# Early staging of the first w_out blocks in the idle w_lo slots, with the weight loads and splits around it reordered

A Trainium2 kernel in raw Bass, reviewed for correctness before it was run.

## The reference

~~~python
import jax, jax.numpy as jnp
from jax import lax
import numpy as np
D_MODEL = 1024
BATCH = 1
SEQ = 1024
DEPTH = 1
DEC_BATCH = 8
DEC_SEQ = 1
PAST_LEN = 8192
PAGE_SIZE = 128
N_META = 16
RET_HEADS = 4
RET_HEAD_DIM = 128
RET_W = RET_HEADS * RET_HEAD_DIM
CONV_CH = D_MODEL - RET_W
CONV_WIDTH = 31
CHUNK = 128
ROPE_BASE = 10000.0
D_FF = ((8 * D_MODEL // 3 + 255) // 256) * 256
IN_COLS = 4 * RET_W + 2 * CONV_CH
EPS = 1e-6
kernel_name = "hymba_retnet_conformer_decode_step"
def rms_norm(x, w):
    x32 = x.astype(jnp.float32)
    y = x32 * lax.rsqrt(jnp.mean(x32 * x32, axis=-1, keepdims=True) + EPS)
    return (y * w.astype(jnp.float32)).astype(x.dtype)
def log_gammas():
    return jnp.log(1.0 - 2.0 ** (-5.0 - jnp.arange(RET_HEADS, dtype=jnp.float32)))
def rotary(x, pos):
    half = RET_HEAD_DIM // 2
    inv = 1.0 / (ROPE_BASE ** jnp.linspace(0.0, 1.0, half, dtype=jnp.float32))
    ang = pos.astype(jnp.float32)[:, None] * inv[None, :]
    cos = jnp.cos(ang)[None, :, None, :]
    sin = jnp.sin(ang)[None, :, None, :]
    x1, x2 = x[..., :half], x[..., half:]
    return jnp.concatenate([x1 * cos - x2 * sin, x1 * sin + x2 * cos], axis=-1)
def retention_chunkwise(q, k, v):
    B, L, H, Dh = q.shape
    pad = CHUNK - N_META
    padf = lambda t: jnp.pad(t, ((0, 0), (pad, 0), (0, 0), (0, 0)))
    Lp = L + pad
    nc = Lp // CHUNK
    qc = padf(q).reshape(B, nc, CHUNK, H, Dh)
    kc = padf(k).reshape(B, nc, CHUNK, H, Dh)
    vc = padf(v).reshape(B, nc, CHUNK, H, Dh)
    lg = log_gammas()
    idx = jnp.arange(CHUNK, dtype=jnp.float32)
    diff = idx[:, None] - idx[None, :]
    mask = jnp.where(diff[None] >= 0, jnp.exp(lg[:, None, None] * jnp.maximum(diff, 0.0)[None]), 0.0)
    dec_end = jnp.exp(lg[:, None] * (CHUNK - 1 - idx)[None, :])
    dec_start = jnp.exp(lg[:, None] * (idx + 1.0)[None, :])
    chunk_dec = jnp.exp(lg * CHUNK)
    scores = jnp.einsum('bnihd,bnjhd->bnhij', qc, kc) * mask[None, None]
    o_intra = jnp.einsum('bnhij,bnjhe->bnihe', scores, vc)
    kv = jnp.einsum('bnjhd,bnjhe->bnhde', kc * dec_end.T[None, None, :, :, None], vc)
    def step(R, kv_n):
        return chunk_dec[None, :, None, None] * R + kv_n, R
    R_final, R_prev = lax.scan(step, jnp.zeros((B, H, Dh, Dh), jnp.float32), jnp.moveaxis(kv, 1, 0))
    R_prev = jnp.moveaxis(R_prev, 0, 1)
    o_inter = jnp.einsum('bnihd,bnhde->bnihe', qc, R_prev) * dec_start.T[None, None, :, :, None]
    o = (o_intra + o_inter).reshape(B, Lp, H, Dh)[:, pad:]
    return o, R_final
def retention_recurrent(q, k, v, S0):
    g = jnp.exp(log_gammas())[None, :, None, None]
    def step(S, qkv):
        q_t, k_t, v_t = qkv
        S = g * S + jnp.einsum('bhd,bhe->bhde', k_t, v_t)
        return S, jnp.einsum('bhd,bhde->bhe', q_t, S)
    S, o = lax.scan(step, S0, (jnp.moveaxis(q, 1, 0), jnp.moveaxis(k, 1, 0), jnp.moveaxis(v, 1, 0)))
    return jnp.moveaxis(o, 0, 1), S
def conformer_conv(a, b, buf, conv_w, conv_b, ln_g, ln_b):
    u = a * jax.nn.sigmoid(b)
    cat = jnp.concatenate([buf.astype(u.dtype), u], axis=1)
    y = lax.conv_general_dilated(cat, conv_w[:, None, :].astype(u.dtype), window_strides=(1,),
                                 padding='VALID', dimension_numbers=('NWC', 'WIO', 'NWC'),
                                 feature_group_count=CONV_CH) + conv_b
    new_buf = cat[:, -(CONV_WIDTH - 1):]
    y32 = y.astype(jnp.float32)
    mu = jnp.mean(y32, axis=-1, keepdims=True)
    var = jnp.mean(jnp.square(y32 - mu), axis=-1, keepdims=True)
    yn = (y32 - mu) * lax.rsqrt(var + EPS) * ln_g.astype(jnp.float32) + ln_b.astype(jnp.float32)
    return jax.nn.silu(yn).astype(a.dtype), new_buf
def layer(h, pos, ret_state, conv_buf, n_mix_pre, n_mix_post, n_ffn_pre, n_ffn_post,
          w_in, conv_w, conv_b, ln_g, ln_b, w_out, w_ffn_in, w_ffn_out):
    B, T, _ = h.shape
    xn = rms_norm(h, n_mix_pre)
    proj = xn @ w_in
    q, k, v, g, a, b = jnp.split(proj, [RET_W, 2 * RET_W, 3 * RET_W, 4 * RET_W, 4 * RET_W + CONV_CH], axis=-1)
    heads = lambda t: t.astype(jnp.float32).reshape(B, T, RET_HEADS, RET_HEAD_DIM)
    qh = rotary(heads(q), pos)
    kh = rotary(heads(k), pos) * (RET_HEAD_DIM ** -0.5)
    vh = heads(v)
    if ret_state is None:
        o, new_ret = retention_chunkwise(qh, kh, vh)
    else:
        o, new_ret = retention_recurrent(qh, kh, vh, ret_state.astype(jnp.float32))
    o = o * lax.rsqrt(jnp.mean(o * o, axis=-1, keepdims=True) + EPS)
    ret_out = (o.reshape(B, T, RET_W) * jax.nn.silu(g.astype(jnp.float32))).astype(h.dtype)
    conv_out, new_buf = conformer_conv(a, b, conv_buf, conv_w, conv_b, ln_g, ln_b)
    mix = jnp.concatenate([ret_out, conv_out], axis=-1) @ w_out
    h = h + rms_norm(mix, n_mix_post)
    xf = rms_norm(h, n_ffn_pre)
    gate, up = jnp.split(xf @ w_ffn_in, [D_FF], axis=-1)
    h = h + rms_norm((jax.nn.silu(gate) * up) @ w_ffn_out, n_ffn_post)
    return h, new_ret, new_buf
def setup_inputs(seed: int = 0) -> dict:
    key = jax.random.key(seed)
    ks = jax.random.split(key, 20)
    f32 = jnp.float32
    nrm = lambda k, shape, s: jax.random.normal(k, shape, f32) * s
    gain = lambda k: 1.0 + nrm(k, (DEPTH, D_MODEL), 0.05)
    return {
        "x_prompt": nrm(ks[0], (BATCH, SEQ, D_MODEL), 1.0),
        "x_sample": nrm(ks[1], (DEC_BATCH, DEC_SEQ, D_MODEL), 1.0),
        "state_ret": nrm(ks[2], (DEPTH, DEC_BATCH, RET_HEADS, RET_HEAD_DIM, RET_HEAD_DIM), 0.1),
        "state_conv": nrm(ks[3], (DEPTH, DEC_BATCH, CONV_WIDTH - 1, CONV_CH), 0.5),
        "meta_tokens": nrm(ks[4], (N_META, D_MODEL), 1.0),
        "norm_mix_pre": gain(ks[5]),
        "norm_mix_post": gain(ks[6]),
        "norm_ffn_pre": gain(ks[7]),
        "norm_ffn_post": gain(ks[8]),
        "w_in": nrm(ks[9], (DEPTH, D_MODEL, IN_COLS), D_MODEL ** -0.5),
        "conv_w": nrm(ks[10], (DEPTH, CONV_WIDTH, CONV_CH), CONV_WIDTH ** -0.5),
        "conv_b": nrm(ks[11], (DEPTH, CONV_CH), 0.02),
        "conv_ln_g": 1.0 + nrm(ks[12], (DEPTH, CONV_CH), 0.05),
        "conv_ln_b": nrm(ks[13], (DEPTH, CONV_CH), 0.02),
        "w_out": nrm(ks[14], (DEPTH, RET_W + CONV_CH, D_MODEL), (RET_W + CONV_CH) ** -0.5),
        "w_ffn_in": nrm(ks[15], (DEPTH, D_MODEL, 2 * D_FF), D_MODEL ** -0.5),
        "w_ffn_out": nrm(ks[16], (DEPTH, D_FF, D_MODEL), D_FF ** -0.5),
    }
def reference(x_prompt, x_sample, state_ret, state_conv, meta_tokens, norm_mix_pre, norm_mix_post,
              norm_ffn_pre, norm_ffn_post, w_in, conv_w, conv_b, conv_ln_g, conv_ln_b, w_out,
              w_ffn_in, w_ffn_out):
    B = x_prompt.shape[0]
    meta = jnp.broadcast_to(meta_tokens.astype(x_prompt.dtype)[None], (B, N_META, D_MODEL))
    hp = jnp.concatenate([meta, x_prompt], axis=1)
    pos_p = jnp.arange(SEQ + N_META)
    hs = x_sample
    pos_s = PAST_LEN + jnp.arange(x_sample.shape[1])
    ret_p_list, conv_p_list, ret_s_list, conv_s_list = [], [], [], []
    for l in range(DEPTH):
        lw = (norm_mix_pre[l], norm_mix_post[l], norm_ffn_pre[l], norm_ffn_post[l], w_in[l], conv_w[l],
              conv_b[l], conv_ln_g[l], conv_ln_b[l], w_out[l], w_ffn_in[l], w_ffn_out[l])
        zero_buf = jnp.zeros((B, CONV_WIDTH - 1, CONV_CH), hp.dtype)
        hp, r_p, c_p = layer(hp, pos_p, None, zero_buf, *lw)
        hs, r_s, c_s = layer(hs, pos_s, state_ret[l], state_conv[l], *lw)
        ret_p_list.append(r_p); conv_p_list.append(c_p)
        ret_s_list.append(r_s); conv_s_list.append(c_s)
    y_prompt = hp[:, N_META:]
    y_sample = hs
    ret_prompt = jnp.stack(ret_p_list)
    conv_prompt = jnp.stack(conv_p_list)
    ret_sample = jnp.stack(ret_s_list)
    conv_sample = jnp.stack(conv_s_list)
    return (y_prompt, y_sample, ret_prompt, conv_prompt, ret_sample, conv_sample)
_drawn_inputs = setup_inputs
def setup_inputs(seed=0):
    import zlib
    import numpy as np
    out = dict(_drawn_inputs(seed))
    spreads = {}
    factors = {'conv_ln_b': 4.899}
    for name, (base, spread) in spreads.items():
        noise = np.random.default_rng([zlib.crc32(name.encode()), seed]).standard_normal(out[name].shape)
        drawn = base * np.exp(spread * noise) if base else spread * noise
        out[name] = __import__('jax').numpy.asarray(drawn.astype(out[name].dtype))
    for name, factor in factors.items():
        out[name] = (out[name] * factor).astype(out[name].dtype)
    return out
~~~

## The kernel before

This version passed the check below.

Parts that the change does not touch are left out, as marked.

~~~python
from contextlib import ExitStack
import concourse.bass as bass
from concourse import mybir
ALU = mybir.AluOpType
ACT = mybir.ActivationFunctionType
AX_X = mybir.AxisListType.X
F32 = mybir.dt.float32
F32R = mybir.dt.float32r
P = 128
D = 1024
SEQ = 1024
META = 16
NS = 8
H = 4
DH = 128
RW = H * DH
CC = D - RW
CT = CC // P
CW = 31
DFF = 2816
KT = D // P
EPS = 1e-6
PAST = 8192
ROPE_BASE = 10000.0
T_IN = META + SEQ + NS
T_OUT = SEQ + NS
TILES = SEQ // P
IN_CHUNKS = [(0, 350), (350, 350), (700, T_IN - 700)]
QG_CHUNKS = [(META, 350 - META)] + IN_CHUNKS[1:]
MIX_TILES = [(0, 3), (3, 6), (6, TILES)]
OUT_CHUNKS = [(0, 3 * P), (3 * P, 3 * P), (6 * P, T_OUT - 6 * P)]
UPAD = CW - 1
UCOLS = UPAD + T_IN
NG = DFF // (2 * P)
SLOTS = 4
FRAW = 3
HALF = T_OUT // 2
SUBW = (2 * P, HALF - 2 * P)
X1W = SUBW[1] // 2
MIX_RING = 4
RING = 7
AHEAD = 6
MIX_AHEAD = 3
CATCH_UP = {7: (10, 11), 8: (12, 13), 9: (14, 15), 10: (16,), 11: (17,), 12: (18,), 13: (19,)}
QUAD = HALF // 2
DOWN_P = (0, 1, 3, 2, 4, 6, 5)
DOWN_QUADRANT = ((0, 0), (1, 0), (0, 1), (1, 1), (1, 1), (0, 0), (1, 0))
DOWN_ACT = (0, 2, 3, 1, 0, 1, 2)
ACT_COUNT = (1, 4, 3, 2, 5, 7, 6)
ACC_LAST = 28 * (NG - 1)
FIRST_JOBS = ((0, 0), (1, 0), (0, 1), (1, 1), (0, 2), (1, 2))
N_IN = 24
N_OUT = 8
TAPS = (CT - 1) * CW
OUT_TILES = [(i * P, P) for i in range(TILES)] + [(SEQ, NS)]
MIX_PRODUCTS = {8: (-7, -6, -5), 9: (-4, -3), 10: (-2, -1)}
OPERAND = (0, 4, 2, 3, 5, 1, 6)
LAST_ORDER = (5, 7, 3, 4, 6, 1, 8, 0, 2)
DOWN_ORDER = (2, 1, 0)
DOWN_CHUNKS = ((0, 2 * P), (2 * P, HALF - P), (HALF + P, HALF - P))
Y_STEPS = (9, 12, 15, 17, 19, 21, 23)
Y_PAIRS = (0, 1, 0, 1, 0, 1, 0, 2, 1)
GAIN_PAIRS = {7: 3, 8: 2}
LEADS = 2
C_DECEND, C_DECMETA, C_EPS = 128, 132, 136
N_TAB = 140
def gammas():
    return [1.0 - 2.0 ** (-5.0 - h) for h in range(H)]
def build(nc, x_prompt, x_sample, state_ret, state_conv, meta, n_mix_pre, n_mix_post, n_ffn_pre,
# ... lines 70 to 73 left out
    with ctx:
        def at(name, shape, off, dt=F32):
            return nc.alloc_sbuf_tensor_at(name, shape, dt, offset=off)
        def sem(name):
            return ctx.enter_context(nc.semaphore(name))
        A = (nc.sbuf_base + 31) // 32 * 32
        half_in, half_out = KT * T_IN * 4, KT * T_OUT * 4
        B = A + 2 * half_in
        C = B + 2 * half_in
        CTAIL = C + SLOTS * 4096 + SLOTS * 8192
        DD = CTAIL + SLOTS * 4096
# ... lines 85 to 87 left out
        x1 = at("x1", [P, 2, 2, 28, X1W], A, F32R)
        x1_f = at("x1_f", [P, 2, 2, 28, X1W], A)
        e_s1, e_s2, e_s3, e_sg = [at(n, [P, HALF], A + 56 * SUBW[1] * 4 + i * (HALF * 4 + 16))
                                  for i, n in enumerate(("e_s1", "e_s2", "e_s3", "e_sg"))]
        o_last = at("o_last", [P, 9, D], A)
        x_st = at("x_st", [P, 9, D], B)
        xs_st = at("xs_st", [P, 3, D], B + 9 * 4096)
        tile_b = T_IN * 4
        qT = at("qT", [P, H, T_IN], B)
        kT = at("kT", [P, H, T_IN], B + 4 * tile_b)
        vT = at("vT", [P, H, T_IN], B + 8 * tile_b)
        gT = at("gT", [P, H, T_IN], B + 12 * tile_b)
        rope = at("rope", [P, 2, T_IN], B + 12 * tile_b)
        swp = at("swp", [P, 2, 350], B + 14 * tile_b)
        rc = at("rc", [P, 2, 350], B + 15 * tile_b)
        junk0 = at("junk0", [P, D], B + 15 * tile_b)
        mixT = at("mixT", [P, SLOTS, T_OUT], B + 4 * tile_b)
        f_first = at("f_first", [P, 2, D], B + 4 * tile_b + SLOTS * T_OUT * 4)
        t_first = at("t_first", [P, 3, D // 2], B + 4 * tile_b + SLOTS * T_OUT * 4 + 2 * 4096)
        ffn_acc = at("ffn_acc", [P, KT, T_OUT], B + 4 * tile_b)
        h = [at(f"h_ring{i}", [P, D], B + 4096 * i) for i in range(3)]
        x_a = at("x_a", [P, 8, P], B + 3 * 4096)
        act_hi = at("act_hi", [P, 4, HALF], B, F32R)
        act_lo = at("act_lo", [P, 4, HALF], B + 2 * T_OUT * 4, F32R)
        x0_hi = at("x0_hi", [P, 28, SUBW[0]], B + 12 * tile_b, F32R)
        x0_junk = at("x0_junk", [P, 28, SUBW[0]], B + 12 * tile_b)
        h_sc = at("h_sc", [P, D], C + 3 * 4096)
        raw = at("raw", [P, SLOTS, D], C)
        state_sb = at("state_sb", [P, H, NS, DH], C)
        w_hi = at("w_hi", [P, SLOTS, D], C + SLOTS * 4096, F32R)
        w_lo = at("w_lo", [P, SLOTS, D], C + SLOTS * 4096 + SLOTS * 4096, F32R)
        q_spread = at("q_spread", [P, H * NS, H * NS], C + SLOTS * 4096 + SLOTS * 4096 + 3 * 4096)
        f_raw = at("f_raw", [P, FRAW, D], C + 4 * 4096)
        f_sum = at("f_sum", [P, 2, D // 2], C + 7 * 4096)
        x_diff_t = at("x_diff", [P, HALF], C + 28 * SUBW[0] * 4 - (2 * half_in - 12 * tile_b))
        x_side_t = at("x_side", [P, HALF], C + 28 * SUBW[0] * 4 - (2 * half_in - 12 * tile_b) + HALF * 4 + 16)
        x_diff, x_side = x_diff_t[:, :], x_side_t[:, :]
        x0_lo = at("x0_lo", [P, 28, SUBW[0]], CTAIL, F32R)
        x0_sum = at("x0_sum", [P, 28, SUBW[0]], CTAIL)
        keep = CTAIL + 28 * SUBW[0] * 4
        gain_mp = at("gain_mp", [P, D], keep)
        gain_fp = at("gain_fp", [P, D], keep + 4096)
        m_sc = at("m_sc", [P, D], keep + 8192)
        ring_at = [C + (8 + i) * 4096 for i in range(4)] + [keep + i * 4096 for i in range(3)]
        w_ring = [at(f"w_ring{i}", [P, 2, D // 2], o, F32R) for i, o in enumerate(ring_at)]
        fx_hi = [at(f"fx_hi{f}", [P, D], ring_at[2 * f], F32R) for f in range(2)]
        fx_lo = [at(f"fx_lo{f}", [P, D], ring_at[2 * f + 1], F32R) for f in range(2)]
        h_fin = [at(f"h_fin{t}", [P, D], A + 4096 * (9 + t) if t < 5 else B + 12 * tile_b + 4096 * (t - 5))
                 for t in range(9)]
        g_last = at("g_last", [P, D], B + 12 * tile_b + 4 * 4096)
        g_diag = at("g_diag", [P, KT, P], B + 12 * tile_b + 6 * 4096)
        sq_last = at("sq_last", [P, D], B + 12 * tile_b + 5 * 4096)
        mask = at("mask", [P, H, P], CTAIL)
        R = at("R", [P, 2, H, DH], CTAIL + 2048)
        ST = at("ST", [P, 2, H, P], CTAIL + 6144)
        sqj = at("sqj", [P, H, DH], CTAIL + 10240)
        kcol = at("kcol", [P, H, NS], CTAIL + 12288)
        v_s = at("v_s", [NS, H, DH], CTAIL + 14336)
        gain_pre = at("gain_pre", [P, D], CTAIL + 2048)
        sconv = at("sconv", [4 * (CW - 1), 2, CC], CTAIL + 6144)
        sprod = at("sprod", [P, CT, NS, CW - 1], CTAIL + 10240)
        cwrows = at("cwrows", [CW + 3, CC], CTAIL + 14080)
        tapp = at("tapp", [P, 2, SEQ], CTAIL + 6144)
# ... lines 151 to 167 left out
        ps = ctx.enter_context(nc.psum_tensor("ps", [P, 8, 512], F32))
# ... lines 169 to 174 left out
        s_cwT, s_cw, s_scT, s_sp = (sem(n) for n in (
            "convw_transposed", "convw_copied", "sconv_transposed", "sample_conv_products"))
        raw_in = [sem(f"raw_in{r}") for r in range(SLOTS)]
        s_whi, s_wlo = sem("w_hi_done"), sem("w_lo_done")
        s_job = sem("in_job_done")
        s_ab, s_t1, s_vg = sem("ab_evacuated"), sem("qk_times_cos"), sem("vg_evacuated")
        s_glu, s_sw, s_rot = sem("glu_done"), sem("qk_swapped"), sem("qk_rotated")
# ... lines 182 to 195 left out
        s_yT, s_bn, s_lvar, s_lrstd, s_nm, s_yn, s_ynT, s_cs, s_chi, s_clo = (sem(n) for n in (
            "y_transposed", "bn_stats_and_aggr", "ln_var", "ln_rstd", "ln_shift", "y_normed",
            "yn_transposed", "conv_out", "conv_hi", "conv_lo"))
        s_state = [sem(f"state_in_then_out{i}") for i in range(H)]
        s_os, s_qsp, s_ossq, s_osvar, s_osr, s_osn, s_osb, s_osg, s_oshi, s_oslo = (
            sem(n) for n in ("os_done", "sample_q_spread", "os_sumsq", "os_var", "os_rstd", "os_normed", "os_back", "os_gated",
                             "os_hi", "os_lo"))
# ... lines 203 to 224 left out
        h_scr = nc.dram_tensor("h_scratch", [T_OUT, D], F32, kind="Internal").ap()
        v_scr = nc.dram_tensor("v_scratch", [NS, RW], F32, kind="Internal").ap()
# ... lines 227 to 312 left out
        CREDIT_AB = 6
# ... lines 314 to 336 left out
        def _(sp):
# ... lines 338 to 344 left out
            w_in_v = w_in[0].rearrange("(k p) n -> p k n", p=P)
            w_out_v = w_out[0].rearrange("(k p) n -> p k n", p=P)
            w_gu_v = w_ffn_in[0].rearrange("(k p) n -> p k n", p=P)
            def load_unit(r, cols, done):
                sp.wait_ge(s_wlo, done)
                sp.dma_start(raw[:, r, :].rearrange("p (k n) -> p k n", k=KT), cols).then_inc(raw_in[r], 16)
            def load_ab(un):
                c0 = 4 * RW + un % 2 * CC + un // 2 * P
                load_unit(un % SLOTS, w_in_v[:, :, c0:c0 + P], un + 1)
            load_ab(0)
            load_x(4)
# ... lines 356 to 362 left out
            sp.dma_start(sconv[:, :, :], state_conv[0].rearrange("(j b) w c -> (b w) j c", j=2)).then_inc(s_misc, 16)
            load_ab(2)
            load_ab(3)
            sp.dma_start(rope[:, :, :], tab_rope.rearrange("a p n -> p a n")).then_inc(s_tab2, 16)
            sp.dma_start(mask[:, :, :], tab_mask.rearrange("p (a n) -> p a n", a=H)).then_inc(s_tab2, 16)
            sp.dma_start(conv_sample[0, :, 0:CW - 2, :], state_conv[0, :, 1:CW - 1, :]).then_inc(s_csout, 16)
            for un in range(SLOTS, 2 * SLOTS):
                load_ab(un)
            with sp.Fori(2, 6) as g:
                for r in range(SLOTS):
                    sp.wait_ge(s_wlo, SLOTS * g + r + 1)
                    sp.dma_start(raw[:, r, :].rearrange("p (k n) -> p k n", k=KT),
                                 w_in_v[:, :, bass.ds((g - 2) * RW + r * P, P)]).then_inc(raw_in[r], 16)
            sp.wait_ge(s_wlo, SLOTS + N_IN)
            for i in range(H):
                sp.dma_start(state_sb[:, i], state_ret[0, :, i].rearrange("b d e -> d b e")).then_inc(s_state[i], 16)
            sp.wait_ge(s_vs, 1)
            sp.dma_start(v_scr[:, :], v_s[:, :, :].rearrange("p a n -> p (a n)")).then_inc(s_vout, 16)
            sp.wait_ge(s_smc, 2)
            sp.dma_start(conv_prompt[0, 0], last_u).then_inc(s_cpout, 16)
            sp.dma_start(conv_sample[0, :, CW - 2, :], new_u).then_inc(s_csout, 16)
            sp.wait_ge(s_vout, 16)
            for b in range(NS):
                if b < 2:
                    sp.wait_ge(s_ptap, CW - 1)
                else:
                    sp.wait_ge(s_vbd, b - 1)
                sp.dma_start(v_rows[:, b % 2, :], v_scr[b:b + 1, :].to_broadcast([P, RW])).then_inc(s_vb[b % 2], 16)
            sp.wait_ge(s_vbd, NS)
            for i in range(H):
                sp.dma_start(ret_sample[0, :, i].rearrange("b d e -> d b e"), state_sb[:, i]).then_inc(s_state[i], 16)
            for r in range(SLOTS):
                sp.wait_ge(s_state[r], 32)
                sp.wait_ge(s_os, r + 1)
                load_unit(r, w_out_v[:, :, r * P:(r + 1) * P], N_IN + r + 1)
            sp.wait_ge(s_R, TILES + 1)
            sp.dma_start(ret_prompt[0, 0].rearrange("h d e -> d h e"), R[:, TILES % 2]).then_inc(s_rp, 16)
            for r in range(SLOTS):
                load_unit(r, w_out_v[:, :, (SLOTS + r) * P:(SLOTS + r + 1) * P], N_IN + SLOTS + r + 1)
            sp.wait_ge(s_kv, TILES + 1)
            for up in range(2):
                sp.dma_start(f_first[:, up, :].rearrange("p (k n) -> p k n", k=KT),
                             w_gu_v[:, :, up * DFF:up * DFF + P]).then_inc(fraw_in[up], 16)
            sp.wait_ge(s_clo, len(MIX_TILES) + 1)
            sp.wait_ge(s_rlo, len(MIX_TILES))
            sp.wait_ge(s_oslo, 1)
            sp.wait_ge(s_rp, 16)
            sp.dma_start(gain_mp[:, :], n_mix_post[0:1, :].to_broadcast([P, D])).then_inc(s_gains, 16)
            sp.dma_start(gain_fp[:, :], n_ffn_pre[0:1, :].to_broadcast([P, D])).then_inc(s_gains, 16)
            def load_h(t):
                c0, n = OUT_TILES[t]
                src = x_prompt[0, c0:c0 + n, :] if t < TILES else x_sample[:, 0, :]
                sp.dma_start(h[t % 3][0:n, :], src).then_inc(s_h_in[t % 3], 16)
            def load_gate_up(slot, g, e, up):
                sp.dma_start(f_raw[:, slot, :].rearrange("p (k n) -> p k n", k=KT),
                             w_gu_v[:, :, bass.ds(g * (2 * P) + (e * P + up * DFF), P)]).then_inc(fraw_in[slot], 16)
            def load_down(slot, g, e):
                sp.dma_start(f_raw[:, slot, :],
                             w_ffn_out[0, bass.ds(g * (2 * P) + e * P, P), :]).then_inc(fraw_in[slot], 16)
            def load_down_half(slot, g, mh):
                sp.dma_start(f_raw[:, slot, :].rearrange("p (e n) -> p e n", e=2),
                             w_ffn_out[0, bass.ds(g * (2 * P), 2 * P), mh * (D // 2):(mh + 1) * (D // 2)].rearrange(
                                 "(e p) n -> p e n", p=P)).then_inc(fraw_in[slot], 16)
            for t in range(3):
                load_h(t)
            for t in range(9):
                c0, n = OUT_TILES[t]
                sp.wait_ge(s_h, t + 1)
                sp.dma_start(h_scr[c0:c0 + n, :], h[t % 3][0:n, :]).then_inc(s_spill[t % 3], 16)
                if 1 <= t and t + 2 < 9:
# ... lines 433 to 489 left out
            for i in range(H):
                sp.wait_ge(s_state[i], 32)
            sp.wait_ge(s_cpout, 16)
            sp.wait_ge(s_csout, 32)
        @block.gpsimd
        def _(pool):
# ... lines 496 to 502 left out
            for t in range(9):
                n = rows_of(t)
                power(st[0:n, 20 + t:21 + t], st[0:n, 10 + t:11 + t], s_var, t + 1, s_rstd)
                if t == 3:
                    pool.wait_ge(s_whi, 1)
                    g.tensor_tensor(w_lo[:, 0, :], raw[:, 0, :], w_hi[:, 0, :].bitcast(F32),
                                    ALU.subtract).then_inc(s_wlo, 1)
            def pool_tap(k):
# ... lines 511 to 540 left out
            def spread_q():
                pool.wait_ge(s_job, 3 * N_IN)
                g.memset(q_spread[:, :, :], 0.0).then_inc(s_qsp, 1)
                pool.wait_ge(s_qsp, 1)
# ... lines 545 to 548 left out
            for hh in range(H):
                pool.wait_ge(s_state[hh], 16)
                g.tensor_scalar(state_sb[:, hh], state_sb[:, hh], gam[hh], None, ALU.mult).then_inc(s_sgam, 1)
            for n in range(TILES):
# ... lines 553 to 690 left out
                out_power(o + 1)
                out_add(o)
            out_power(6)
            out_power(7)
            out_power(8)
            out_add(5)
        @block.scalar
        def _(act):
            s = nc.scalar
            act.dma_start(x_st[0:META, 0, :], meta[:, :]).then_inc(s_x[0], 16)
            act.dma_start(x_st[META:META + NS, 0, :], x_sample[:, 0, :]).then_inc(s_x[0], 16)
            act.sem_inc(s_ab, CREDIT_AB)
            act.sem_inc(s_vg, CREDIT_AB)
            act.sem_inc(s_wo, CREDIT_AB)
            def x_square(t):
                n = rows_of(t)
                act.wait_ge(s_x[t], 32 if t == 0 else 16)
                if t >= 1:
                    act.wait_ge(s_ss, t)
                s.activation(junk0[0:n, :], x_st[0:n, t, :], ACT.Square,
                             accum_out=st[0:n, t:t + 1]).then_inc(s_ss, 1)
            def x_hi(t):
                act.wait_ge(s_xT, t + 1)
                src = ps2[:, x_pair(t), :].rearrange("p (k n) -> p k n", k=KT)
                if t == 0:
                    s.copy(xn_hi[:, :, 0:META], src[:, :, 0:META])
                    s.copy(xn_hi[:, :, META + SEQ:T_IN], src[:, :, META:META + NS]).then_inc(s_xhi, 1)
                else:
                    c0 = META + (t - 1) * P
                    s.copy(xn_hi[:, :, c0:c0 + P], src).then_inc(s_xhi, 1)
            def w_split_hi(n):
                act.wait_ge(raw_in[n % SLOTS], 16 * (n // SLOTS + 1))
                m = n - SLOTS
                if 0 <= m < N_IN - SLOTS:
                    act.wait_ge(s_job, len(FIRST_JOBS) if m < 2 else 3 * (m + 1))
                if N_IN - SLOTS <= m < N_IN:
                    act.wait_ge(s_job, 3 * N_IN - SLOTS + m - (N_IN - SLOTS) + 1)
                elif m >= N_IN:
                    act.wait_ge(s_wojob, 2 * SLOTS + m - N_IN + 1)
                s.copy(w_hi[:, n % SLOTS, :], raw[:, n % SLOTS, :]).then_inc(s_whi, 1)
            x_square(0)
            x_square(1)
            x_square(2)
            x_hi(0)
            x_square(3)
            x_hi(1)
            w_split_hi(0)
            x_hi(2)
            x_square(4)
            x_hi(3)
            x_square(5)
            w_split_hi(1)
            for t in range(4, 9):
                if t + 2 < 9:
                    x_square(t + 2)
                x_hi(t)
            def tap_product(k):
                w = CW - 1 - k
                win = u[:, 0, META + w:META + w + SEQ]
                if k == 0:
                    act.wait_ge(s_glu, 3)
                    s.activation(cacc[:, 1, :], win, ACT.Identity, bias=cw[:, 0, CW:CW + 1],
                                 scale=cw[:, 0, w:w + 1]).then_inc(s_pprod, 1)
                else:
                    if k == 1:
                        act.wait_ge(s_sp, 9)
                    if k >= 3:
                        act.wait_ge(s_ptap, k - 2)
                    s.activation(tapp[:, k % 2, :], win, ACT.Copy, scale=cw[:, 0, w:w + 1]).then_inc(s_pprod, 1)
            for un in range(N_IN - SLOTS):
                if un != 1:
                    w_split_hi(un + LEADS)
                kind, r = divmod(un, 4)
                if un < 8:
                    kind, r = un % 2, un // 2
                for uu, c in unit_parts(un):
# ... lines 767 to 769 left out
                    if un == 0:
                        kind = uu
                    act.wait_ge(s_job, j + 1)
                    src = ps[:, in_bank(uu, c), 0:n]
                    if kind == 0:
                        s.copy(u[:, r, UPAD + c0:UPAD + c0 + n], src).then_inc(s_ab, 1)
                    elif kind == 1:
                        if jg >= 2:
                            act.wait_ge(s_glu, jg - 1)
                        s.activation(swp[:, jg % 2, 0:n], src, ACT.Sigmoid).then_inc(s_ab, 1)
                    elif kind <= 3:
                        jj = j - 24
                        act.wait_ge(s_glu, 12)
                        if jj >= 2:
                            act.wait_ge(s_rot, jj - 1)
                        s.copy(swp[0:64, j % 2, 0:n], src[64:128]).then_inc(s_sw, 1)
                        s.copy(swp[64:128, j % 2, 0:n], src[0:64]).then_inc(s_sw, 1)
                    else:
                        s.copy(vT[:, r, c0:c0 + n], src).then_inc(s_vg, 1)
                    if j == 1:
                        w_split_hi(1 + LEADS)
                    if j == 2:
                        act.wait_ge(s_cwT, 1)
                        s.copy(cw[:, :, :], ps[:, 6, 0:CT * (CW + 3)].rearrange("p (a n) -> p a n", a=CT)).then_inc(s_cw, 1)
                    if 2 <= un < 8:
                        tap_product(3 * (un - 2) + c)
                    elif 24 <= j < 48 and j % 2:
                        tap_product(18 + (j - 24) // 2)
                    elif j == 48:
                        tap_product(CW - 1)
            w_split_hi(N_IN - 2)
            w_split_hi(N_IN - 1)
            def g_silu(j):
                c0, n = QG_CHUNKS[j // H]
                act.wait_ge(s_job, 3 * (N_IN - SLOTS) + j + 1)
                act.wait_ge(s_rot, 24)
                s.activation(gT[:, j % H, c0:c0 + n], ps[:, 6, 0:n], ACT.Silu).then_inc(s_vg, 1)
            g_silu(0)
            act.wait_ge(s_ptap, CW - 1)
            act.wait_ge(s_smT, 1)
            s.copy(last_u, ps[0:CW - 1, 4, :]).then_inc(s_smc, 1)
            s.copy(new_u, ps[0:NS, 5, :]).then_inc(s_smc, 1)
            s.copy(v_s[:, :, :], ps[0:NS, 2, :].rearrange("p (a n) -> p a n", a=H)).then_inc(s_vs, 1)
            s.copy(ST[0:META, 0], ps[0:META, 0, :].rearrange("p (a n) -> p a n", a=H)).then_inc(s_vm, 1)
            def v_tok(n):
                c0 = META + n * P
                act.wait_ge(s_vTt, n + 1)
                s.copy(vT[:, :, c0:c0 + P], ps[:, 0, :].rearrange("p (a n) -> p a n", a=H)).then_inc(s_vtok, 1)
            def ret_hi(i):
                a, b = MIX_TILES[i]
                act.wait_ge(s_ret, b)
                s.copy(mix[i][:, 0, 0:H, mix_cols(i)], gT[:, :, META + a * P:META + b * P]).then_inc(s_rhi, 1)
            def conv_hi(i):
                if i == 0:
                    act.wait_ge(s_job, 3 * N_IN)
                act.wait_ge(s_cs, CT * (MIX_TILES[i][1] if i < len(MIX_TILES) else TILES + 1))
                src = u[:, :, META + MIX_TILES[i][0] * P:META + MIX_TILES[i][1] * P] if i < 3 else ys[:, :, :]
                s.copy(mix[min(i, 2)][:, 0, H:KT, mix_cols(i)], src).then_inc(s_chi, 1)
            def wo_evac(i):
                c0, w = OUT_CHUNKS[i // SLOTS]
                act.wait_ge(s_kv, TILES - 1 if i == 0 else TILES + 1)
                act.wait_ge(s_wojob, i + 1)
                s.copy(mixT[:, i % SLOTS, c0:c0 + w], ps[:, out_bank(i), 0:w]).then_inc(s_wo, 1)
            def y_norm(n):
                m = P if n < TILES else NS
                q = 80 + 3 * (n % 2)
                act.wait_ge(s_nm, n + 1)
                if n >= 2:
                    act.wait_ge(s_ynT, n - 1)
                if n == 0:
                    act.wait_ge(s_tap, TAPS)
                    act.wait_ge(s_ptap, CW - 1)
                s.activation(yn[0:m, n % 2, :], ps[0:m, 7, :], ACT.Identity,
                             bias=st[0:m, q + 2:q + 3], scale=st[0:m, q + 1:q + 2]).then_inc(s_yn, 1)
            def y_silu(n):
                m = P if n < TILES else NS
                c0 = META + n * P
                act.wait_ge(s_ynT, n + 1)
                for ct in range(CT):
                    dst = u[:, ct, c0:c0 + P] if n < TILES else ys[:, ct, :]
                    s.activation(dst, ps[:, 7, ct * P:ct * P + m], ACT.Silu,
                                 bias=cw[:, ct, CW + 2:CW + 3], scale=cw[:, ct, CW + 1:CW + 2]).then_inc(s_cs, 1)
            g_silu(1)
            v_tok(0)
            for n in range(TILES):
                if n + 1 < TILES:
                    v_tok(n + 1)
                if n == 6:
                    w_split_hi(N_IN)
                if n == 7:
                    w_split_hi(N_IN + 3)
                if n >= 1:
                    y_silu(n - 1)
                if n == 6:
                    w_split_hi(N_IN + 1)
                if n < 5:
                    g_silu(2 * n + 2)
                act.wait_ge(s_O, n + 1)
                if n == 0:
                    act.wait_ge(s_csout, 32)
                if n >= 1:
                    act.wait_ge(s_red, n)
                s.activation(sqj[:, :, :], ps[:, o_bank(n), :].rearrange("p (a n) -> p a n", a=H),
                             ACT.Square).then_inc(s_sq, 1)
                if n == 6:
                    wo_evac(0)
                    w_split_hi(N_IN + 2)
                if n == 7:
                    wo_evac(1)
                    conv_hi(1)
                    wo_evac(2)
                y_norm(n)
                if n < 5:
                    g_silu(2 * n + 3)
                if n == 5:
                    conv_hi(0)
                    ret_hi(0)
                if n == 7:
                    ret_hi(1)
                    wo_evac(3)
            y_silu(7)
            y_norm(8)
            wo_evac(4)
            y_silu(8)
            act.wait_ge(s_os, H)
            s.activation(ost[:, :], ps[0:H * NS, 5, P:2 * P], ACT.Square,
                         accum_out=st[0:H * NS, 59:60]).then_inc(s_ossq, 1)
            conv_hi(2)
            conv_hi(3)
            wo_evac(5)
            act.wait_ge(s_osr, 1)
            s.activation(ost[:, :], ps[0:H * NS, 5, P:2 * P], ACT.Copy,
                         scale=st[0:H * NS, 61:62]).then_inc(s_osn, 1)
            ret_hi(2)
            wo_evac(6)
            wo_evac(7)
            act.wait_ge(s_osg, 1)
            s.copy(mix[2][:, 0, 0:H, mix_cols(3)], osT[:, :, :]).then_inc(s_oshi, 1)
            for i in range(2 * SLOTS, 3 * SLOTS):
                wo_evac(i)
                w_split_hi(N_IN + i - SLOTS)
            def junk(step, n):
                return x0_junk[0:n, 20:28, P:2 * P] if step < 6 else x1_f[0:n, 1, 0, 20:28, 0:P]
            def square(dst, src, n, acc, done):
                s.activation(dst, src.rearrange("p (k n) -> p k n", k=8), ACT.Square, accum_out=acc).then_inc(done, 1)
            def mix_sum(t, step):
                n = OUT_TILES[t][1]
                act.wait_ge(s_mT, t + 1)
                if t == 1:
# ... lines 919 to 929 left out
            def x_own(t):
# ... lines 931 to 934 left out
                if t % 2 == 0:
                    if t >= 2:
                        act.wait_ge(s_xs32, t)
                        act.wait_ge(s_xs14, t)
                    s.copy(x_a[:, :, 0:n], src[:, :, 0:n]).then_inc(s_xa, 1)
                    s.copy(xh[:, 0:8], x_rows(t, src if t == TILES else src[:, :, 0:n])).then_inc(s_fhi, 1)
                if t % 2 or t == TILES:
                    s.copy(xh[:, 8:12], x_rows(t, src[:, 4:8, :], False)).then_inc(s_fhi, 1)
            def x_sums_hi(t):
                xh, _, xs = x_block(t)
                p2 = t // 2 * 2
                act.wait_ge(s_xs32, p2 + 2)
                s.copy(xh[:, 12:20], xs[:, 12:20]).then_inc(s_shi, 1)
                act.wait_ge(s_xs14, p2 + 2)
                s.copy(xh[:, 20:28], xs[:, 20:28]).then_inc(s_shi, 1)
            def w_op_hi(g, k, first=False):
                w_op_ready(act, g, k, first)
# ... lines 952 to 960 left out
                else:
                    act.wait_ge(s_pd, products(g, k - RING, 1, first))
                s.copy(w_slot(k, 0), w_op(k, first)).then_inc(s_ohi, 1)
            def p1_copy(g, e, first, k):
                for ss in subs_of(first, k):
                    act.wait_ge(s_pd, products(g, k, ss, first))
                    s.copy(e_s1[:, sub_cols(ss)], ps[:, 2 * ss, 0:SUBW[ss]]).then_inc(s_s1, 1)
            def gate2_silu(g, e, first, k):
                for ss in subs_of(first, k):
# ... lines 970 to 975 left out
            def act_hi_of(slot, src):
                s.copy(act_hi[:, slot, :], src).then_inc(s_ahi, 1)
            def act_hi_half(g, e, th):
                act.wait_ge(s_p2 if th else s_p1, 4 * g + 2 * e + 2)
# ... lines 980 to 985 left out
            def down_w_hi(g, f):
                act.wait_ge(fraw_in[1 + f], 32 * g + 32)
                act.wait_ge(s_pd, products(g, 8 + 2 * f, 1, False))
                s.copy(fx_hi[f][:, :], f_raw[:, 1 + f, :]).then_inc(s_ohi, 1)
            def product_step(g, k, first, last=False):
                e, p = part_of(k)
# ... lines 992 to 1068 left out
        @block.vector
        def _(dve):
            v = nc.vector
            dve.sem_inc(s_wlo, SLOTS)
            dve.sem_inc(s_t1, CREDIT_AB)
            def x_var(t):
                n = rows_of(t)
                dve.wait_ge(s_ss, t + 1)
                v.tensor_scalar(st[0:n, 10 + t:11 + t], st[0:n, t:t + 1], 1.0 / D, EPS,
                                ALU.mult, ALU.add).then_inc(s_var, 1)
            def x_scale(t):
                n = rows_of(t)
                dve.wait_ge(s_rstd, t + 1)
                if t >= 3:
                    dve.wait_ge(s_xT, t - 2)
                v.scalar_tensor_tensor(out=xs_st[0:n, t % 3, :], in0=x_st[0:n, t, :],
                                       scalar=st[0:n, 20 + t:21 + t], in1=gain_pre[0:n, :],
                                       op0=ALU.mult, op1=ALU.mult).then_inc(s_xs, 1)
            def x_lo(t):
                dve.wait_ge(s_xhi, t + 1)
                src = ps2[:, x_pair(t), :].rearrange("p (k n) -> p k n", k=KT)
                if t == 0:
                    v.tensor_tensor(xn_lo[:, :, 0:META], src[:, :, 0:META],
                                    xn_hi[:, :, 0:META].bitcast(F32), ALU.subtract)
                    v.tensor_tensor(xn_lo[:, :, META + SEQ:T_IN], src[:, :, META:META + NS],
                                    xn_hi[:, :, META + SEQ:T_IN].bitcast(F32), ALU.subtract).then_inc(s_xlo, 1)
                else:
                    c0 = META + (t - 1) * P
                    v.tensor_tensor(xn_lo[:, :, c0:c0 + P], src, xn_hi[:, :, c0:c0 + P].bitcast(F32),
                                    ALU.subtract).then_inc(s_xlo, 1)
            def w_split_lo(n):
                dve.wait_ge(s_whi, n + 1)
                v.tensor_tensor(w_lo[:, n % SLOTS, :], raw[:, n % SLOTS, :],
                                w_hi[:, n % SLOTS, :].bitcast(F32), ALU.subtract).then_inc(s_wlo, 1)
            def conv_tap(k):
                ct, w = 1 + k // CW, CW - 1 - k % CW
                win = u[:, ct, META + w:META + w + SEQ]
                if k >= 1:
                    dve.wait_ge(s_tap, k)
                if w == CW - 1:
                    dve.wait_ge(s_glu, 3 * (ct + 1))
                    v.tensor_scalar(tap_acc, win, cw[:, ct, w:w + 1], cw[:, ct, CW:CW + 1],
                                    ALU.mult, ALU.add).then_inc(s_tap, 1)
                else:
                    v.scalar_tensor_tensor(out=win if w == 0 else tap_acc, in0=win,
                                           scalar=cw[:, ct, w:w + 1], in1=tap_acc,
                                           op0=ALU.mult, op1=ALU.add).then_inc(s_tap, 1)
            x_var(0)
            x_var(1)
            dve.wait_ge(s_gpre, 16)
            x_scale(0)
            x_scale(1)
            x_var(2)
            x_lo(0)
            x_scale(2)
            x_var(3)
            x_scale(3)
            x_lo(1)
            x_lo(2)
            x_var(4)
            x_lo(3)
            x_scale(4)
            x_var(5)
            x_scale(5)
# ... lines 1133 to 1532 left out
        def _(pe):
# ... lines 1534 to 1544 left out
            def unit(r, c, c0, n, mhi, mlo):
                out = ps[:, in_bank(r, c), 0:n]
                for k in range(KT):
                    ins = three_pass(out, w_hi[:, r, k * P:(k + 1) * P], w_lo[:, r, k * P:(k + 1) * P],
                                     mhi[:, k, c0:c0 + n], mlo[:, k, c0:c0 + n], k == 0, k == KT - 1)
                return ins
# ... lines 1551 to 1559 left out
            def first_job(un, c, tiles=9, k0=0, k1=KT):
# ... lines 1561 to 1565 left out
                for k in range(k0, k1):
                    ins = three_pass(ps[:, in_bank(un, c), 0:n], w_hi[:, un, k * P:(k + 1) * P],
                                     w_lo[:, un, k * P:(k + 1) * P], xn_hi[:, k, c0:c0 + n], xn_lo[:, k, c0:c0 + n],
                                     k == 0, k == KT - 1)
                if k1 == KT:
                    ins.then_inc(s_job, 1)
            def keep_busy(n):
                for _ in range(n):
# ... lines 1574 to 1599 left out
            for un in (2, 3):
                for c in range(3):
                    first_job(un, c)
            project(1, 2, None, s_ab, IN_CHUNKS, xn_hi, xn_lo, s_job, 3 * SLOTS)
            project(2, 3, (s_ab, 24), s_t1, QG_CHUNKS, xn_hi, xn_lo, s_job)
            project(3, 4, None, s_t1, IN_CHUNKS, xn_hi, xn_lo, s_job, 3 * SLOTS)
            project(4, 5, (s_t1, 24), s_vg, IN_CHUNKS, xn_hi, xn_lo, s_job)
            def g_job(j):
                r, (c0, n) = j % H, QG_CHUNKS[j // H]
# ... lines 1609 to 1614 left out
                for k in range(KT):
                    ins = three_pass(ps[:, 6, 0:n], w_hi[:, r, k * P:(k + 1) * P], w_lo[:, r, k * P:(k + 1) * P],
                                     xn_hi[:, k, c0:c0 + n], xn_lo[:, k, c0:c0 + n], k == 0, k == KT - 1)
                ins.then_inc(s_job, 1)
            g_job(0)
            pe.wait_ge(s_vg, CREDIT_AB + 12)
# ... lines 1621 to 1687 left out
            def sample_o(hh):
# ... lines 1689 to 1692 left out
                for b in range(NS):
                    j = hh * NS + b
                    ins = mm(ps[0:H * NS, 5, P:2 * P], q_spread[:, j, :], state_sb[:, hh, b, :],
                             start=j == 0, stop=j == H * NS - 1, skip_group_check=True)
                ins.then_inc(s_os, 1)
            def out_job(i):
                c, r = divmod(i, SLOTS)
# ... lines 1700 to 1717 left out
                for k in range(KT):
                    ins = three_pass(ps[:, out_bank(i), 0:n], w_hi[:, r, k * P:(k + 1) * P],
                                     w_lo[:, r, k * P:(k + 1) * P], mix[c][:, 0, k, :],
                                     mix[c][:, 1, k, :], k == 0, k == KT - 1)
                ins.then_inc(s_wojob, 1)
# ... lines 1723 to 1776 left out
            def out_tok(t):
# ... lines 1778 to 1787 left out
                for r0, m in ((0, 2), (2, 2)) if t == 0 else ((0, 4),):
                    if t == 0:
                        pe.wait_ge(s_wlo, SLOTS + N_IN + SLOTS + r0 + m)
                    for k in range(KT):
                        kc = slice(k * P, (k + 1) * P)
                        ins = three_pass(ps[0:n, 2 * pair + 1, r0 * P:(r0 + m) * P], mix[c][:, 0, k, o:o + n],
                                         mix[c][:, 1, k, o:o + n], w_hi[:, r0:r0 + m, kc], w_lo[:, r0:r0 + m, kc],
                                         k == 0, k == KT - 1)
                ins.then_inc(s_wojob, 1)
# ... lines 1797 to 1965 left out
_INS = ["x_prompt", "x_sample", "state_ret", "state_conv", "meta_tokens", "norm_mix_pre", "norm_mix_post",
        "norm_ffn_pre", "norm_ffn_post", "w_in", "conv_w", "conv_b", "conv_ln_g", "conv_ln_b", "w_out",
        "w_ffn_in", "w_ffn_out"]
_OUTS = [(1, SEQ, D), (NS, 1, D), (1, 1, H, DH, DH), (1, 1, CW - 1, CC), (1, NS, H, DH, DH), (1, NS, CW - 1, CC)]
def kernel(**inputs):
# ... lines 1971 to 1979 left out
    for name, a in arrays.items():
        args.append(nc.dram_tensor(name, a.shape, F32, kind="ExternalInput").ap())
    for i, shape in enumerate(_OUTS):
        args.append(nc.dram_tensor(f"out_{i}", shape, F32, kind="ExternalOutput").ap())
# ... lines 1984 to 1987 left out
~~~

## The change

The output projection's first weight blocks used to wait until `state_sb`, which shares bytes with `raw`, had been written out and read by the sample heads. The change loads blocks 0 to 2 into `wo_raw`, a view of `w_lo` slots 0 to 2, as soon as the last gate job on each slot is done, and splits them in place. ScalarE can then make their high parts at tile 5 instead of tile 6. Blocks 4 to 6 are prefetched into `raw[0..2]` once the state bytes are free, and slot 3 keeps its old path because `q_spread` occupies `w_lo[3]`.

~~~diff
--- before.py
+++ after.py
@@ -115,8 +115,9 @@
         raw = at("raw", [P, SLOTS, D], C)
         state_sb = at("state_sb", [P, H, NS, DH], C)
         w_hi = at("w_hi", [P, SLOTS, D], C + SLOTS * 4096, F32R)
         w_lo = at("w_lo", [P, SLOTS, D], C + SLOTS * 4096 + SLOTS * 4096, F32R)
+        wo_raw = at("wo_raw", [P, 3, D], C + SLOTS * 4096 + SLOTS * 4096)
         q_spread = at("q_spread", [P, H * NS, H * NS], C + SLOTS * 4096 + SLOTS * 4096 + 3 * 4096)
         f_raw = at("f_raw", [P, FRAW, D], C + 4 * 4096)
         f_sum = at("f_sum", [P, 2, D // 2], C + 7 * 4096)
         x_diff_t = at("x_diff", [P, HALF], C + 28 * SUBW[0] * 4 - (2 * half_in - 12 * tile_b))
@@ -390,16 +391,21 @@
                 sp.dma_start(v_rows[:, b % 2, :], v_scr[b:b + 1, :].to_broadcast([P, RW])).then_inc(s_vb[b % 2], 16)
             sp.wait_ge(s_vbd, NS)
             for i in range(H):
                 sp.dma_start(ret_sample[0, :, i].rearrange("b d e -> d b e"), state_sb[:, i]).then_inc(s_state[i], 16)
-            for r in range(SLOTS):
+            for r in range(3):
+                sp.wait_ge(s_job, 3 * N_IN - SLOTS + r + 1)
+                sp.dma_start(wo_raw[:, r, :].rearrange("p (k n) -> p k n", k=KT),
+                             w_out_v[:, :, r * P:(r + 1) * P]).then_inc(raw_in[r], 16)
+            sp.wait_ge(s_state[3], 32)
+            sp.wait_ge(s_os, SLOTS)
+            load_unit(3, w_out_v[:, :, 3 * P:4 * P], N_IN + SLOTS)
+            for r in range(3):
                 sp.wait_ge(s_state[r], 32)
-                sp.wait_ge(s_os, r + 1)
-                load_unit(r, w_out_v[:, :, r * P:(r + 1) * P], N_IN + r + 1)
+                load_unit(r, w_out_v[:, :, (SLOTS + r) * P:(SLOTS + r + 1) * P], N_IN)
             sp.wait_ge(s_R, TILES + 1)
             sp.dma_start(ret_prompt[0, 0].rearrange("h d e -> d h e"), R[:, TILES % 2]).then_inc(s_rp, 16)
-            for r in range(SLOTS):
-                load_unit(r, w_out_v[:, :, (SLOTS + r) * P:(SLOTS + r + 1) * P], N_IN + SLOTS + r + 1)
+            load_unit(3, w_out_v[:, :, 7 * P:8 * P], N_IN + 2 * SLOTS)
             sp.wait_ge(s_kv, TILES + 1)
             for up in range(2):
                 sp.dma_start(f_first[:, up, :].rearrange("p (k n) -> p k n", k=KT),
                              w_gu_v[:, :, up * DFF:up * DFF + P]).then_inc(fraw_in[up], 16)
@@ -718,17 +724,18 @@
                 else:
                     c0 = META + (t - 1) * P
                     s.copy(xn_hi[:, :, c0:c0 + P], src).then_inc(s_xhi, 1)
             def w_split_hi(n):
+                src = wo_raw if N_IN <= n < N_IN + 3 else raw
                 act.wait_ge(raw_in[n % SLOTS], 16 * (n // SLOTS + 1))
                 m = n - SLOTS
                 if 0 <= m < N_IN - SLOTS:
                     act.wait_ge(s_job, len(FIRST_JOBS) if m < 2 else 3 * (m + 1))
                 if N_IN - SLOTS <= m < N_IN:
                     act.wait_ge(s_job, 3 * N_IN - SLOTS + m - (N_IN - SLOTS) + 1)
                 elif m >= N_IN:
                     act.wait_ge(s_wojob, 2 * SLOTS + m - N_IN + 1)
-                s.copy(w_hi[:, n % SLOTS, :], raw[:, n % SLOTS, :]).then_inc(s_whi, 1)
+                s.copy(w_hi[:, n % SLOTS, :], src[:, n % SLOTS, :]).then_inc(s_whi, 1)
             x_square(0)
             x_square(1)
             x_square(2)
             x_hi(0)
@@ -853,16 +860,12 @@
             v_tok(0)
             for n in range(TILES):
                 if n + 1 < TILES:
                     v_tok(n + 1)
-                if n == 6:
-                    w_split_hi(N_IN)
                 if n == 7:
                     w_split_hi(N_IN + 3)
                 if n >= 1:
                     y_silu(n - 1)
-                if n == 6:
-                    w_split_hi(N_IN + 1)
                 if n < 5:
                     g_silu(2 * n + 2)
                 act.wait_ge(s_O, n + 1)
                 if n == 0:
@@ -872,19 +875,21 @@
                 s.activation(sqj[:, :, :], ps[:, o_bank(n), :].rearrange("p (a n) -> p a n", a=H),
                              ACT.Square).then_inc(s_sq, 1)
                 if n == 6:
                     wo_evac(0)
-                    w_split_hi(N_IN + 2)
                 if n == 7:
                     wo_evac(1)
                     conv_hi(1)
                     wo_evac(2)
                 y_norm(n)
                 if n < 5:
                     g_silu(2 * n + 3)
                 if n == 5:
+                    w_split_hi(N_IN)
                     conv_hi(0)
                     ret_hi(0)
+                    w_split_hi(N_IN + 1)
+                    w_split_hi(N_IN + 2)
                 if n == 7:
                     ret_hi(1)
                     wo_evac(3)
             y_silu(7)
@@ -1096,10 +1101,11 @@
                     c0 = META + (t - 1) * P
                     v.tensor_tensor(xn_lo[:, :, c0:c0 + P], src, xn_hi[:, :, c0:c0 + P].bitcast(F32),
                                     ALU.subtract).then_inc(s_xlo, 1)
             def w_split_lo(n):
+                src = wo_raw if N_IN <= n < N_IN + 3 else raw
                 dve.wait_ge(s_whi, n + 1)
-                v.tensor_tensor(w_lo[:, n % SLOTS, :], raw[:, n % SLOTS, :],
+                v.tensor_tensor(w_lo[:, n % SLOTS, :], src[:, n % SLOTS, :],
                                 w_hi[:, n % SLOTS, :].bitcast(F32), ALU.subtract).then_inc(s_wlo, 1)
             def conv_tap(k):
                 ct, w = 1 + k // CW, CW - 1 - k % CW
                 win = u[:, ct, META + w:META + w + SEQ]
~~~

## The check

The check is the build for the chip, then a run in the instruction-level simulator with its race detector on. The run must end, and the outputs must be finite and agree with the reference within bounds. The ways it can end:

A. it passes
B. a data race: two accesses to the same memory (SBUF, PSUM or DRAM) that nothing orders, a PSUM bank conflict among them
C. a semaphore race: a wait that different increments can meet, or an increment or clear that is not ordered with a wait and can change what the wait sees
D. deadlock or hang: instructions wait on each other for ever, whether the build finds the cycle, the simulator stops, or the run times out
E. NaN or inf turns up in an output or on the way
F. wrong values: finite, but they differ from the reference by more than the check allows
G. a read of memory that was never written or still holds another tile's data, or an access out of bounds
H. the build refuses the kernel: no space, an operand or instruction that the hardware rules do not allow, or a check of the builder such as low-precision accumulation
I. the chip stops the program with an error

## The review, before the run

**Memory under `wo_raw`: safe.** It starts at `C + 32768`, the base of `w_lo`, and covers slots 0 to 2. `q_spread` takes 32·32·4 = 4096 bytes at slot 3, so the two do not meet. The last in-projection reader of `w_lo[r]` is gate job 8+r, which raises `s_job` to 60+8+r+1 = 69+r. The DMA waits for `3 * N_IN - SLOTS + r + 1` = 69+r.

**In-place split: safe.** ScalarE copies `wo_raw[r]` to `w_hi[r]`. VectorE waits `s_whi` ≥ n+1 and then writes `w_lo[r]` over the same bytes, element on element. The source test `N_IN <= n < N_IN + 3` picks units 24, 25 and 26. Unit 27 still reads `raw[3]`.

**Order of `s_whi` and `s_wlo`: unchanged.** ScalarE still splits 24, 25, 26, 27, then 28 to 31. `w_hi[r]` is rewritten only after `s_job` 69+r.

**`raw` over `state_sb`: safe.** `raw[r]` is the same 4096 bytes as `state_sb[:, r]`. Before any reload, SP has waited `s_os` ≥ 4, and for each r `s_state[r]` ≥ 32. Old `raw` readers ended before the state was loaded, by the wait `SLOTS + N_IN`.

**Slot 3: safe.** Its seventh load has `s_state[3]` ≥ 32 and `s_os` ≥ 4. Its eighth waits `s_wlo` ≥ N_IN + 8 = 32. With the credit of 4 that means split 27 is done, so the seventh increment was consumed first.

**`raw_in[0..2]`: least trust.** Each gets six loads in the projection (96), then the `wo_raw` load (to 112), then the load of block 4+r (to 128). `w_split_hi(24 + r)` waits `16 * (n // SLOTS + 1)` = 112. `w_split_hi(28 + r)` waits 128.

The old eighth load waited `N_IN + SLOTS + r + 1`, i.e. `s_wlo` ≥ 29+r, so split 24+r had already passed its 112 wait. The new one is `load_unit(r, ..., N_IN)`, which waits `s_wlo` ≥ 24. SP passed 28 long before, so this wait orders nothing.

What remains before the eighth load is `s_state[3]`, `s_os` ≥ 4 and `s_state[r]`. None names the seventh load or the split that consumes it. The state outputs come from earlier DMAs. `s_os` comes from `sample_o`, which reads `q_spread` and `state_sb`, not w_out. In the old order `sample_o(r)` had to precede the load of w_out block r, so nothing visible places it after the new split.

Two DMAs on `raw_in[r]` can therefore be in flight together, one to `wo_raw[r]` and one to `raw[r]`. From 96, either one's 16 increments, or a mixture, meets the wait for 112. ScalarE could then copy `wo_raw[r]` before it has landed. Issue from the same SP queue does not help: the Trainium skill's page on DMA says completion is not FIFO per issuing engine, and gives this shared-semaphore case as a source of stale reads. The rest of the kernel avoids the pattern with `s_vb[b % 2]`, `s_h_in[t % 3]` and one `raw_in` per slot.

**Deadlock: less likely.** ScalarE now blocks at tile 5, before `conv_hi(0)`, `ret_hi(0)` and `v_tok(7)`, on loads that need `s_vbd` ≥ 8 and `s_job` ≥ 71. `g_silu(11)` is issued at tile 4, so the job count is reachable. The old code already needed `s_vbd` = 8 before `w_split_hi(24)` at the top of tile 6. Only a hidden dependence of `s_vbd` on those three moved steps would close a cycle.

**Numerics and shapes: safe.** The arithmetic, blocks and layouts are the same. Block indices 0–3 and 4–7 are each loaded once.

A data race on `wo_raw` is the consequence of the same gap and could be the report instead. A pass needs `sample_o(3)` to sit on TensorE behind waits for splits 24 to 26, or a check that ignores the overlap.

A 17%, B 10%, C 62%, D 7%, E 1%, F 1%, G 1%, H 1%, I 0%.

Forecast: C.

## The result

The version failed with a semaphore race.

~~~text
SemaphoreRace: SP (I-270) increments semaphore 125:raw_in0 from 112 to 128 and is not ordered after Activation (I-1618)'s wait for it >= 112, which can be met by SP (I-259) (incremented it to 112) and also by this update: on hardware the wait may pass after either.
~~~

## The repair

A later version passed the same check. Against the failing version:

~~~diff
--- before.py
+++ after.py
@@ -395,18 +395,19 @@
             for r in range(3):
                 sp.wait_ge(s_job, 3 * N_IN - SLOTS + r + 1)
                 sp.dma_start(wo_raw[:, r, :].rearrange("p (k n) -> p k n", k=KT),
                              w_out_v[:, :, r * P:(r + 1) * P]).then_inc(raw_in[r], 16)
             sp.wait_ge(s_state[3], 32)
             sp.wait_ge(s_os, SLOTS)
             load_unit(3, w_out_v[:, :, 3 * P:4 * P], N_IN + SLOTS)
             for r in range(3):
                 sp.wait_ge(s_state[r], 32)
+                sp.wait_ge(s_whi, N_IN + r + 1)
                 load_unit(r, w_out_v[:, :, (SLOTS + r) * P:(SLOTS + r + 1) * P], N_IN)
             sp.wait_ge(s_R, TILES + 1)
             sp.dma_start(ret_prompt[0, 0].rearrange("h d e -> d h e"), R[:, TILES % 2]).then_inc(s_rp, 16)
             load_unit(3, w_out_v[:, :, 7 * P:8 * P], N_IN + 2 * SLOTS)
             sp.wait_ge(s_kv, TILES + 1)
             for up in range(2):
                 sp.dma_start(f_first[:, up, :].rearrange("p (k n) -> p k n", k=KT),
                              w_gu_v[:, :, up * DFF:up * DFF + P]).then_inc(fraw_in[up], 16)
             sp.wait_ge(s_clo, len(MIX_TILES) + 1)
~~~

## Why

**The fault.** `raw_in[r]` counts the weight loads of slot r, 16 for each. For r = 0, 1 and 2 the six projection loads (units r, r+4, …, r+20) bring it to 96. The new `wo_raw` load raises it to 112, and the load of block 4+r raises it to 128. ScalarE's `act.wait_ge(raw_in[n % SLOTS], 16 * (n // SLOTS + 1))` asks for 112 in split 24+r and for 128 in split 28+r.

For the wait for 112 to mean that `wo_raw[r]` has landed, the eighth load must not be issued before the seventh has landed. The tool's message asks that the eighth load's increment be ordered after split 24+r's wait, which gives this too. The failing version issues the eighth load as `load_unit(r, w_out_v[:, :, (SLOTS + r) * P:(SLOTS + r + 1) * P], N_IN)`. Inside `load_unit` that is `sp.wait_ge(s_wlo, done)` with done = 24. SP had already waited for `SLOTS + N_IN` = 28 before it loaded the state, so this wait is met at once. The other waits between the two loads are on `s_job` (for the `wo_raw` loads that follow, when r is 0 or 1), `s_state` and `s_os`, besides the `s_wlo` ≥ 28 of slot 3's load, which is also met already. They speak of gate jobs, of the state's output DMAs and of `sample_o`, and none speaks of the split.

**How the message follows.** On `raw_in0` the update to 112 (I-259) is by its value the `wo_raw[0]` load, and the update from 112 to 128 (I-270) is the load of block 4. The ScalarE wait for 112 is that of `w_split_hi(N_IN)`. No chain of waits leads from it back to I-270, so increments of either DMA could meet it.

**What the change removed.** The old eighth load passed `N_IN + SLOTS + r + 1`, that is `s_wlo` ≥ 29+r. With the starting credit of 4, this means the low half of split 24+r is done, and so its high half and its wait on `raw_in[r]` are behind it. Slot 3 kept that form: `N_IN + 2 * SLOTS` = 32 needs split 27 finished. Only slots 0 to 2 lost the order.

**The repair.** It adds one line, `sp.wait_ge(s_whi, N_IN + r + 1)`, before each of the three loads. ScalarE makes its splits in order of n, and each raises `s_whi` by one when its copy is done. A value of 25+r therefore means that split 24+r has waited for 112 and has copied `wo_raw[r]`. The eighth increment now comes after the wait it could have met. This orders the events themselves, so it is a cure and does not merely quiet the check.

The new wait closes no cycle with the splits it names. Splits 24 to 26 need the three `wo_raw` loads, which stand earlier in SP's code. The `N_IN` argument left in `load_unit` still orders nothing, and the repair has no other line.

If three semaphores were free, a separate one for each of the `wo_raw` loads, with split 28+r then waiting for 112 on `raw_in[r]`, would also keep the two counts apart (not run). It would let blocks 4 to 6 load without waiting for the splits.

**Not settled.** The report names `raw_in0` only. By the code, slots 1 and 2 had the same gap, and the repair covers them. Whether the two DMAs overlapped in the simulated run is not shown. Whether a data race on `wo_raw` would have been reported next is not shown either. What the added wait costs in time is not given.

## On a chip

It could do harm: if the block 4+r load were issued before the `wo_raw[r]` load had landed, their increments could mix to 112 and ScalarE would split bytes that are partly old `w_lo` data. This rests on the code and on the Trainium skill's page "DMA: Bandwidth & Descriptors", which reports stale reads on trn2 when two DMAs in flight share a semaphore. How likely the overlap is in this kernel was not run on a chip, and the waits on `s_state` and `s_os` between the two loads make it less likely without excluding it.

## The review in hindsight

The review forecast C, and the tool named, on `raw_in0`, the place it trusted least: the wait for 112 and the step to 128.

The deciding step was to put a number on the `load_unit` argument in both versions. "The old eighth load waited `N_IN + SLOTS + r + 1`, i.e. `s_wlo` ≥ 29+r, so split 24+r had already passed its 112 wait. The new one is `load_unit(r, ..., N_IN)`, which waits `s_wlo` ≥ 24." It then noted that SP had passed 28 long before, and asked of `s_state[3]`, `s_os` and `s_state[r]` what each proves. It left out the `s_job` waits of the later `wo_raw` loads, which prove nothing about the split either.

The placement of `sample_o` on TensorE was something it could not see. It said so, and kept a pass open on that condition. The check on slot 3, whose wait of 32 still proves split 27 done, showed why only three slots were exposed.

## What to carry to other kernels

When loads that share one counting semaphore are moved or retargeted, check for each increment that the wait for the previous count, where there is one, has already been passed, or that the loads it counts have landed before this one is issued, through a chain of waits that can be named. On a semaphore that only counts up, a wait whose threshold the engine has already waited for orders nothing new, so work out its number again after every reordering. A wait that frees the destination buffer does not by itself protect the count: the new load may write free memory and still satisfy an older wait. Hold the later load behind the consumer of the earlier one; the Trainium skill's DMA page asks for one semaphore per in-flight slot.
